# A change to a kernel

A Trainium2 kernel in Tile. Each change is traced through the code before it is run; then its result is given, and at the end why.

## The inputs

From the reference program:

~~~python
D_MODEL = 1024
BATCH = 1
SEQ = 512
DEPTH = 1
N_META = 16
EPS = 1e-6
NEG_INF = -1e30
MLA_HEADS = 16
Q_RANK = 256
KV_RANK = 128
NOPE_DIM = 64
ROPE_DIM = 32
V_DIM = 64
ROPE_THETA = 10000.0
Q_BLOCK = 128
SSM_HEADS = 16
SSM_HEAD_DIM = 64
D_INNER = SSM_HEADS * SSM_HEAD_DIM
SSM_GROUPS = 2
HEADS_PER_GROUP = SSM_HEADS // SSM_GROUPS
D_STATE = 64
CONV_WIDTH = 4
CONV_DIM = D_INNER + 2 * SSM_GROUPS * D_STATE
CHUNK = 128
N_EXPERT_GROUPS = 4
EXPERTS_PER_GROUP = 8
N_EXPERTS = N_EXPERT_GROUPS * EXPERTS_PER_GROUP
TOP_K = 2
D_EXPERT = 256
PROJ_SIZES = (Q_RANK, KV_RANK, ROPE_DIM, D_INNER, CONV_DIM, SSM_HEADS, D_MODEL, D_MODEL)
D_IN_PROJ = Q_RANK + KV_RANK + ROPE_DIM + D_INNER + CONV_DIM + SSM_HEADS + 2 * D_MODEL
kernel_name = "hybrid_mla_ssd_gated_hmoe"
~~~

The reference program's inputs, by name, type and shape:

~~~text
x: float32 [1, 512, 1024]
meta_tokens: float32 [16, 1024]
norm_mix: float32 [1, 1024]
w_in: float32 [1, 1024, 4784]
mla_q_norm: float32 [1, 256]
mla_w_uq: float32 [1, 256, 1536]
mla_kv_norm: float32 [1, 128]
mla_w_ukv: float32 [1, 128, 2048]
ssm_conv_w: float32 [1, 4, 1280]
ssm_conv_b: float32 [1, 1280]
ssm_dt_bias: float32 [1, 16]
ssm_a_log: float32 [1, 16]
ssm_d_skip: float32 [1, 16]
ssm_norm: float32 [1, 1024]
w_branch_attn: float32 [1, 1024, 1024]
w_branch_ssm: float32 [1, 1024, 1024]
w_out: float32 [1, 1024, 1024]
norm_ffn: float32 [1, 1024]
moe_w_group: float32 [1, 1024, 4]
moe_b_group: float32 [1, 4]
moe_w_expert: float32 [1, 1024, 32]
moe_b_expert: float32 [1, 32]
moe_w_gate: float32 [1, 32, 1024, 256]
moe_w_up: float32 [1, 32, 1024, 256]
moe_w_down: float32 [1, 32, 256, 1024]
norm_final: float32 [1024]
~~~

## The kernel

This version passes the check below. Parts that the changes do not touch are left out, as marked.

~~~python
from contextlib import ExitStack, contextmanager
import numpy as np
import concourse.bass as bass
import concourse.tile as tile
from concourse import mybir
from concourse._compat import with_exitstack
F32 = mybir.dt.float32
F32R = mybir.dt.float32r
BF16 = mybir.dt.bfloat16
I32 = mybir.dt.int32
U32 = mybir.dt.uint32
AF = mybir.ActivationFunctionType
ALU = mybir.AluOpType
AX = mybir.AxisListType
PSUM = bass.MemoryType.PSUM
T = 512
NM = 16
L = T + NM
D = 1024
KD = 8
# ... lines 21 to 35 left out
WB = 2
# ... lines 37 to 58 left out
def bcast_row(ap1d, n, parts=128):
    return bass.AP(tensor=ap1d.tensor, offset=ap1d.offset, ap=[[0, parts], [1, n]])
@with_exitstack
def hybrid_layer(ctx: ExitStack, tc, A, out):
# ... lines 63 to 65 left out
    sm = ctx.enter_context(tc.tile_pool(name="sm", bufs=2))
    big = ctx.enter_context(tc.tile_pool(name="big", bufs=1))
    front = ctx.enter_context(ExitStack())
    gr = front.enter_context(tc.tile_pool(name="gr", bufs=NR_))
# ... lines 70 to 73 left out
    wp = wx_.enter_context(tc.tile_pool(name="wp", bufs=2))
# ... lines 75 to 78 left out
    drp = ctx.enter_context(tc.tile_pool(name="drp", bufs=1, space=bass.MemoryType.DRAM))
    @contextmanager
    def in_order(*engines):
# ... lines 82 to 85 left out
        for i in traced[n:]:
            if any(i.engine == e.engine for e in engines):
                k = str(i.engine)
                if k in prev:
                    tc.add_manual_dep(i, prev[k], mybir.DependencyInfo(mybir.DependencyClass.NoSync,
                                                                       mybir.DependencyReason.DATA), reason="in_order")
# ... lines 92 to 96 left out
    def btile(name, dt=F32, n=L, tag="u"):
        t = big.tile([128, KD * L], dt, tag=tag, name=name, bufs=2 if tag == "u" else 1)
        return t[:, :KD * n].rearrange("p (k n) -> p k n", k=KD)
# ... lines 100 to 119 left out
    xin = btile("xin", n=T, tag="v").rearrange("p k n -> p (k n)").rearrange("p (b n) -> p b n", b=4)
    xt = [[xin[:, i, hh * 512:(hh + 1) * 512] for hh in range(2)] for i in range(4)] + [glist("xm", 2, n=T, p=gq)]
    gmix = glist("gmix", 2, n=T, p=gq)
    nc.sync.dma_start(xin[NM:, 0], A["x"][:128 - NM])
    nc.scalar.dma_start(xin[:NM, 0], A["meta"])
    nc.scalar.dma_start(cst[:, :128], A["cst"][:, :128])
    for hh in range(2):
        nc.gpsimd.dma_start(gmix[hh], bcast_row(A["gmix"][hh], T))
    def load_x(i):
        r = slice(i * 128 - NM, min(i * 128 - NM + 128, T))
        if i < 4:
            nc.sync.dma_start(xin[:, i], A["x"][r])
        else:
            for hh in range(2):
                nc.sync.dma_start(xt[4][hh][:NM], A["x"][r, hh * 512:(hh + 1) * 512])
# ... lines 135 to 146 left out
    uh, ul = btile("uh", F32R), btile("ul", F32R)
    ssq = sm.tile([128, 16], F32, tag="ssq", name="ssq", bufs=1)
    rst = sm.tile([128, 8], F32, tag="rst", name="rst", bufs=1)
    def u_rstd(i):
        p = 128 if i < 4 else NM
        junk = gq.tile([128, 2 * GW], BF16, tag="g", name="junk")[:p, :D]
# ... lines 153 to 158 left out
        rstd_small(rst[:p, i:i + 1], ssq[:p, i:i + 1], D, p)
# ... lines 160 to 170 left out
        if (i, hh) in gained:
# ... lines 172 to 177 left out
    def u_split(i, hh):
        p = 128 if i < 4 else NM
        t0 = i * 128
        kk = slice(hh * 4, hh * 4 + 4)
        split_into(uh[:, kk, t0:t0 + p], ul[:, kk, t0:t0 + p], pts.pop((i, hh)))
    last_load = [None]
    def load_w(src, name):
        t = wtile(name)
        last_load[0] = nc.sync.dma_start(t, src)
        return t
    def split_w(src, name, k, eng=dve):
        r = []
        for x in "hl":
            r.append(wp.tile([128, 1024], F32R, tag="w" + x, name=name + x, bufs=WB)
# ... lines 192 to 202 left out
    def proj_w(j):
        if j in wins:
            return wins.pop(j)
        if j % 2 == 0:
            chunk[0] = load_w(A["win"][j // 2], f"win{j // 2}").rearrange("p (k c) -> p k c", k=KD)
# ... lines 208 to 223 left out
    def rms_feat(srcs, rngs, n, tag, nf=(0, 0)):
        sqs = []
        for kk, parts in enumerate(srcs):
# ... lines 227 to 229 left out
            sqs.append(sq)
# ... lines 231 to 267 left out
    with in_order(act, dve, pool, pe, nc.sync):
# ... lines 269 to 294 left out
        nc.sync.dma_start(pv, A["pv"])
        nc.sync.dma_start(cst[:, 128:], A["cst"][:, 128:])
        nc.sync.dma_start(alog, bcast_row(A["alog"], H))
# ... lines 298 to 315 left out
    xs = btile("xs", tag="v")
    bT = gt("bT")
    cd = glist("cd", 2, n=T)
    def conv_tile(j):
        pj = first[1] if j == 8 else proj_full(3 + j if j < 8 else j - 7, f"xbc{j}")
        xp = gt("xp", n=3 + L)
        acc = gt("cacc")
# ... lines 323 to 325 left out
        act.activation(acc, xp[:, 3:], AF.Identity, scale=cwh[:, j * 4 + 3:j * 4 + 4], bias=cwh[:, 40 + j:41 + j])
        for i in (2, 1, 0):
            dve.scalar_tensor_tensor(acc, xp[:, i:i + L], cwh[:, j * 4 + i:j * 4 + i + 1], acc,
                                     op0=ALU.mult, op1=ALU.add)
        th = xp[:, 3:]
        act.activation(th, acc, AF.Tanh)
        if j < 8:
            dve.scalar_tensor_tensor(xs[:, j, :], th, 1.0, acc, op0=ALU.add, op1=ALU.mult)
        elif j == 8:
            dve.scalar_tensor_tensor(bT, th, 1.0, acc, op0=ALU.add, op1=ALU.mult)
        else:
            for g in range(2):
                for d_ in range(2):
                    dve.scalar_tensor_tensor(cd[g][d_ * 64:(d_ + 1) * 64], th[g * 64:(g + 1) * 64, NM:], 1.0,
                                             acc[g * 64:(g + 1) * 64, NM:], op0=ALU.add, op1=ALU.mult)
# ... lines 341 to 343 left out
    nc.gpsimd.dma_start(rope_k[:64], A["rope_k"])
# ... lines 345 to 426 left out
    def gate_z(j):
# ... lines 428 to 431 left out
        sz.append(tz)
# ... lines 433 to 436 left out
    def gate_ssm(j):
        pg = proj_x(22 + j, f"gs{j}")
        sg.append(gt("sg", n=T))
# ... lines 440 to 446 left out
    def ssd_a(c):
# ... lines 448 to 452 left out
        if c != 4:
            lm = g4("lm")
            for i in range(4):
                nc.sync.dma_start(lm[i], bass.AP(tensor=acd.tensor, offset=acd[c, i * 4].offset,
                                                 ap=[[0, 128], [128, 4], [1, 128]]))
            ce = g4("ce", 2)
            for e in range(2):
                for g in range(2):
                    nc.sync.dma_start(ce[g][e * 64:(e + 1) * 64],
                                      bass.AP(tensor=acd.tensor, offset=acd[c, g * 8 + e].offset,
                                              ap=[[0, 64], [256, 4], [1, 128]]))
        for hh in range(2):
# ... lines 465 to 467 left out
            hs = slice(hh * 8, hh * 8 + 8)
# ... lines 469 to 479 left out
        if c != 4:
# ... lines 481 to 487 left out
            for g in range(2):
                pcb = ps("pcb")
                r0 = slice(g * 64, (g + 1) * 64)
# ... lines 491 to 499 left out
    def ssd_b(c):
        n, t0, xdt, xdd, bdup, lm, ce, eal = st_.pop(c)
        prev, nxt = bd[c % 2], bd[0 if c == 4 else (c + 1) % 2]
        if c not in (3, 4):
            for g in range(2):
                for e in range(2):
                    r0 = slice(e * 64, (e + 1) * 64)
                    pool.tensor_tensor(nxt[g][r0, :, r0], prev[g][r0, :, r0],
                                       eal[r0, g][:, :, None].to_broadcast([64, 4, 64]), op=ALU.mult)
        if c != 3:
            for g in range(2):
# ... lines 511 to 513 left out
                for e in range(2):
                    r0 = slice(e * 64, (e + 1) * 64)
# ... lines 516 to 523 left out
                py = ps("py")
# ... lines 525 to 551 left out
    yh, yl = btile("yh", F32R, T, tag="v"), glist("yl", 8, F32R, T, gr)
# ... lines 553 to 557 left out
    for g in range(2):
        r = rms_feat([[yz[g * 4 + k]] for k in range(4)], [(0, T)], 512, f"y{g}", NFILL[g])
        for k in range(4):
            j = g * 4 + k
            dve.scalar_tensor_tensor(yz[j], yz[j], pvs("g_ssm", j), r[:, :T], op0=ALU.mult, op1=ALU.mult)
            split_into(yh[j], yl[j], yz[j])
    filler(99)
    ready, chunks = {}, {}
    def branch_load(wname, i):
        if (wname, i) not in chunks:
            chunks[wname, i] = load_w(A[wname][i], f"{wname}{i}").rearrange("p (k c) -> p k c", k=KD)
# ... lines 569 to 571 left out
    def branch_mms(pb_, wname, j, kk, oh, ol, last, parts="hl"):
# ... lines 573 to 576 left out
        for k in kk if "l" in parts else ():
            pe.matmul(pb_, wl[:, k], oh[k], start=False, stop=(k == last))
# ... lines 579 to 585 left out
    def branch_ssm(n):
        for j in range(bs[0], min(8, bs[0] + n)):
            pb_ = branch_tile("wbs", j, yh, yl)
# ... lines 589 to 592 left out
    wkv = load_w(A["wukv"], "wukv")
    vt = btile("vt", n=T).rearrange("p k n -> p (k n)").rearrange("p (b n) -> p b n", b=4)
    vm = glist("vm", 2, n=T)
    wk_ = [(gt("wkh", F32R, T), gt("wkl", F32R, T)) for _ in range(2)]
    with in_order(act, dve):
        kvh, kvl = split_w(wkv[:, D:], "wv", 2)
# ... lines 599 to 607 left out
    oh = btile("oh", F32R, T, tag="v")
# ... lines 609 to 611 left out
    nc.gpsimd.dma_start(amask, A["amask"])
    nc.gpsimd.dma_start(rq_c, A["rope_q"][0])
    nc.gpsimd.dma_start(rq_s, A["rope_q"][1])
    kq = btile("kq", F32R)
# ... lines 616 to 626 left out
    def load_wq(*which):
        t = wtile("wq").rearrange("p (i n) -> p i n", n=512)
        n = 0
        for c, i0, i1 in which:
            nc.sync.dma_start(t[:, n:n + i1 - i0], A[("wuq", "wuqr")[c]][i0:i1].rearrange("i p n -> p i n"))
# ... lines 632 to 635 left out
    def q_weights(c, i):
# ... lines 637 to 639 left out
        used.append(raw)
# ... lines 641 to 666 left out
    def prep(j):
        pq = ps("pq")
        q_mm(pq, wq2[j // 2], (j % 2) * 128)
        cc = slice(j % 4 * 128, (j % 4 + 1) * 128)
# ... lines 671 to 674 left out
        for e in range(2):
            r0 = slice(e * 64, (e + 1) * 64)
# ... lines 677 to 685 left out
            m0 = slice((h % 4) * 32, (h % 4 + 1) * 32)
# ... lines 687 to 714 left out
    def probs(h, h1=None):
# ... lines 716 to 719 left out
        for parts in ([0], [1], [2, 3, 4]):
# ... lines 721 to 724 left out
            for b in parts:
                q0, q1 = QB[b]
                n, w_ = (128 if b < 4 else NM), q1 - q0
                kb = slice(b * 128, b * 128 + n)
# ... lines 729 to 735 left out
                P.append(pb[:n, c0:c0 + w_])
# ... lines 737 to 762 left out
        return pl
    def spread_sums(j, pl):
        ls, l8 = spare[0] if j < 5 else gt("ls", n=T), sm.tile([128, 8], F32, tag="l8", name="l8", bufs=2)
        act.activation(ls, pl, AF.Copy)
        for e in range(2):
            nc.sync.dma_start(l8[e * 64:(e + 1) * 64], ls[e * 64:e * 64 + 1].rearrange("o (p n) -> o p n", n=8))
        return l8
    last_li = [None]
    def invert(j, l8):
        dve.reciprocal(l8, l8)
        lid = drp.tile([2, T], F32, name=f"lid{j}")
        nc.sync.dma_start(lid.rearrange("e (p n) -> (e p) n", n=8), l8)
        li = spare[1 + j % 2] if j < 5 else gt("li", n=T)
        for e in range(2):
            last_li[0] = nc.sync.dma_start(li[e * 64:(e + 1) * 64], bcast_row(lid[e], T, 64))
        return li
    def norm_mul(j):
        dve.tensor_mul(lis[j], pos.pop(j), lis[j])
    def norm_split(j):
        split_into(oh[j], ol[j], lis.pop(j))
    def invert_here(pl, *mid):
        li = gt("li", n=T)
        for i in range(4):
            dve.reciprocal(li[:, i * 128:(i + 1) * 128], pl[:, i * 128:(i + 1) * 128])
            if i < len(mid):
                mid[i]()
        return li
    branch_w("wbs", 0)
    load_wq((1, 0, 1), (0, 0, 1))
    rotw[0] = q_weights(1, 0)
    branch_ssm(BS[0])
    wq2[0] = q_weights(0, 0)
    rope(0)
    branch_ssm(BS[1])
    rope(1)
    rope_split(0)
    branch_ssm(BS[2])
    prep(0)
    branch_ssm(BS[3])
    find_max(0)
    branch_ssm(BS[4])
    put_max(0)
    find_max(1)
    branch_ssm(8)
    put_max(1)
    for n in range(2, 4):
        rope(n)
    rope_split(1)
    prep(1)
    spare += load_wq((0, 1, 4)) + load_wq((1, 1, 2))
# ... lines 813 to 820 stand in the diff
            h = 2 * j
            if j == 7:
                l8s[5] = spread_sums(5, row_sums(PP[5]))
            P0 = probs(h)
            if j < 7:
                find_max(h + 2)
            if j == 6:
                find_max(h + 3)
            if j - 3 in lis:
                norm_split(j - 3)
            if j < 7 and j - 2 in l8s:
                lis[j - 2] = invert(j - 2, l8s[j - 2])
            if j:
                pos[j - 1] = p_times_v(j - 1, PP[j - 1])
            if j == 6:
                put_max(h + 2)
            if j == 7:
                lis[5] = invert(5, l8s[5])
            PP[j] = P0, probs(h + 1)
            if j == 0:
                find_max(h + 3)
            if j < 6:
                put_max(h + 2)
            if j == 6:
                put_max(h + 3)
            if 0 < j < 6:
                find_max(h + 3)
            if j % 2 == 0 and j > 0:
                rope_split(j // 2 + 1)
            if j < 6:
                prep(j + 2)
            rope(j + 4)
            if j - 2 in lis and j < 7:
                norm_mul(j - 2)
            if 0 < j < 6:
                l8s[j - 1] = spread_sums(j - 1, row_sums(PP[j - 1]))
            if j < 6:
                put_max(h + 3)
            if j == 1:
                wq2[2] = q_weights(0, 2)
            if j == 3:
                wq2[3] = q_weights(0, 3)
        def sums_6():
            l8s[6] = spread_sums(6, row_sums(PP[6]))
        def inverse_6():
            lis[6] = invert(6, l8s[6])
        pos[7] = p_times_v(7, PP[7], dve, sums_6)
        branch_w("wba", 0, pool)
        norm_mul(5)
        pl7 = row_sums(PP[7])
        first_ba = [ps("pbr"), ps("pbr")]
        lis[7] = invert_here(pl7, inverse_6, lambda: norm_split(5))
        branch_w("wba", 1, pool)
        for j in KORD:
            norm_mul(j)
            norm_split(j)
        for parts, kk in (("h", range(5)), ("l", range(5)), ("hl", (5,)), ("hl", KORD)):
            for t in range(2):
# ... lines 879 to 895 stand in the diff
            k = slice(h * 4, h * 4 + 4)
            nc.sync.dma_start(gus[i][:, k], A["moe_gu"][e].rearrange("p (k n) -> p k n", k=KD)[:, k])
    def load_dn(e, parts=None):
        if e >= NE:
            return
        i = e % ND
        if i not in dns:
            dns[i] = mws[DN_AT[i]].tile([128, 2048], F32, tag=f"dn{i}", name=f"dn{i}", bufs=1).rearrange("p (k n) -> p k n", k=2)
        for c in parts or [slice(0, D)]:
            nc.sync.dma_start(dns[i][:, :, c], A["moe_dn"][e].rearrange("p (k n) -> p k n", k=2)[:, :, c])
    early.close()
    mws["0"] = ctx.enter_context(tc.tile_pool(name="mw0", bufs=1, reuse_waits="tile", side="right"))
    rx = ctx.enter_context(tc.tile_pool(name="rx", bufs=2, reuse_waits="tile", side="right"))
    with tc.issue_after(last_li[0].ins):
        branch_load("wba", 1)
        branch_load("wba", 2)
        load_gu(0)
        load_gu(1)
    wrt = rx.tile([128, 360], F32, tag="rx", name="wrt")
    wr, rbias = wrt[:, :320].rearrange("p (k c) -> p k c", k=KD), wrt[:, 320:360]
    for d_, s_ in ((wr, A["wr"]), (rbias, bcast_row(A["rb"], 40))):
        tc.keep_in_program_order(nc.gpsimd.dma_start(d_, s_))
    mhl = {}
    def m_part(x, half, k):
        if (x, half, k // 2) not in mhl:
            mhl[x, half, k // 2] = (gt(f"m{x}", F32R, T, (gl_, gp)[half])
                                    .rearrange("p (b k n) -> p b k n", b=2, k=2))
        return mhl[x, half, k // 2][:, :, k % 2]
    for j in range(8):
        pb_ = first_ba[j] if j < 2 else branch_tile("wba", j, oh, ol)
        mt = gt("mt", n=T)
        dve.scalar_tensor_tensor(mt, ga[j], 1.0, pb_, op0=ALU.add, op1=ALU.mult)
        dve.tensor_add(mt, mt, ms[j])
        for half in range(2):
            split_into(m_part("h", half, j), m_part("l", half, j),
                       mt[:, half * 256:(half + 1) * 256].rearrange("p (b n) -> p b n", b=2))
        if j == 6:
            with tc.issue_after(last_load[0].ins):
                load_gu(2)
                load_dn(0)
    h2 = btile("h2", n=T, tag="v").rearrange("p k n -> p (k n)").rearrange("p (b n) -> p b n", b=4)
    for b in range(4):
        nc.sync.dma_start(h2[:, b], A["x"][b * 128:(b + 1) * 128])
    def out_mm(po, b, k, wh, wl):
        mh, ml = (m_part(x, b // 2, k)[:, b % 2] for x in "hl")
        pe.matmul(po, mh, wh, start=(k == 0), stop=False)
        pe.matmul(po, mh, wl, start=False, stop=False)
        pe.matmul(po, ml, wh, start=False, stop=(k == 7))
    def out_add(po, b, dh):
        dd = slice(dh * 512, (dh + 1) * 512)
        dve.scalar_tensor_tensor(h2[:, b, dd], po, 0.5, h2[:, b, dd], op0=ALU.mult, op1=ALU.add)
    po_ = [ps("pout") for b in range(4)]
    for kh in range(4):
        if kh % 2 == 0:
            t = load_w(A["wout"][kh // 2], f"wo0{kh}").rearrange("p (k c) -> p k c", k=4)
# ... lines 951 to 957 left out
    for kh in range(2):
        t = load_w(A["wout"][2 + kh], f"wo1{kh}").rearrange("p (k c) -> p k c", k=4)
        for k in range(4):
            w1.append((gt("w1h", F32R, T), gt("w1l", F32R, T)))
# ... lines 962 to 965 left out
    load_gu(3)
# ... lines 967 to 985 left out
    def turn(b, hh, po=None):
# ... lines 987 to 990 left out
        for i in range(2):
            c = slice(i * 256, (i + 1) * 256)
            if po is not None and (two or i == 0):
                o = c if two else slice(0, 512)
# ... lines 995 to 998 left out
        nc.sync.dma_start(vd[b * 128:(b + 1) * 128, hh * 512:(hh + 1) * 512], h)
# ... lines 1000 to 1002 left out
        elif hh:
# ... lines 1004 to 1019 left out
    def norm_v(b):
# ... lines 1021 to 1023 left out
        dve.tensor_scalar(t, sq1, 4.0 / D, 4 * EPS, op0=ALU.mult, op1=ALU.add)
        pool.tensor_tensor(rs, t, mhalf[:, :1], op=ALU.pow)
        q = nc.scalar if b < 3 else nc.sync
        last_rs[0] = q.dma_start(vd[b * 128:(b + 1) * 128, D:D + 1], rs)
    oh12s, chosen = [], {}
    def choose(b0, b1):
        nb = b1 - b0
        units = []
        def rtile(shape, dt=F32):
# ... lines 1033 to 1036 left out
            else:
                u = [gt("ru", n=GW, p=gr), 0]
                units.append(u)
# ... lines 1040 to 1086 left out
        for b in range(nb):
            oh12s.append(ohc[:, b0 + b])
# ... lines 1089 to 1091 left out
    def weigh(b0):
# ... lines 1093 to 1098 left out
        dve.tensor_reduce(sg_, eg, axis=AX.X, op=ALU.add)
# ... lines 1100 to 1106 left out
        b1, ak, _, vw = chosen[b0][:4]
        for b in range(b0, b1):
            for b2 in range(b + 1):
                pe.matmul(rk[:, b * 36:(b + 1) * 36], trib if b2 == b else onesb, oh12s[b2],
                          start=(b2 == 0), stop=(b2 == b), skip_group_check=True)
        act.activation(rkg[:, b0:b1], ranks(b0, b1)[:, :, 32:], AF.Copy)
        for k in range(2):
            pool.tensor_tensor(vw[:, :, k, 1].rearrange("p b (g e) -> p b g e", g=4),
                               ak[:, :, k].rearrange("p b (g e) -> p b g e", g=4),
                               rkg[:, b0:b1, :, None].to_broadcast([128, b1 - b0, 4, 8]), op=ALU.mult)
    def ranks(b0, b1):
        return rk[:, b0 * 36:b1 * 36].rearrange("p (b e) -> p b e", e=36)
    def find_slots(b0):
        b1, ak, vt_, vw, wk, rt_, rkk, rr = chosen[b0][:8]
        nb = b1 - b0
        dve.tensor_mul(rt_, ak, ranks(b0, b1)[:, :, None, :32].to_broadcast([128, nb, 2, 32]))
        dve.tensor_reduce(rkk, rt_, axis=AX.X, op=ALU.add)
        dve.tensor_tensor(rr, io64[:, None, None, :].to_broadcast([128, nb, 2, 64]),
                          rkk[:, :, :, None].to_broadcast([128, nb, 2, 64]), op=ALU.is_equal)
    def place(b0, dst, v):
        b1, rr = chosen[b0][0], chosen[b0][7]
        for b in range(b0, b1):
            for k in range(2):
                for par in range(2):
                    x = chosen[b0][v][:, b - b0, k]
                    o = dst[par * 64:(par + 1) * 64, :16 if v == 2 else 32]
                    if v != 2:
                        o = o.rearrange("p (v e) -> p v e", v=2)
                    pe.matmul(o, rr[:, b - b0, k], x[..., par::2],
                              start=(b == 0 and k == 0), stop=(b == 3 and k == 1), skip_group_check=True)
    def overflow(b0):
        b1, ak, vt_, vw, wk, rt_, rkk, rr, wx = chosen[b0][:9]
        g4_ = chosen[b0][12][5]
        pool.tensor_tensor(g4_, ohc[:, b0:b1, 32:], rkg[:, b0:b1], op=ALU.mult)
        pool.tensor_tensor(g4_[:, :, :2], g4_[:, :, :2], g4_[:, :, 2:], op=ALU.add)
        pool.tensor_tensor(gk[:, b0:b1], g4_[:, :, 0], g4_[:, :, 1], op=ALU.add)
        pool.tensor_scalar(wx, rkk, CAP - 0.5, None, op0=ALU.is_gt)
        pool.tensor_scalar(g4_[:, :, 2], gk[:, b0:b1], GCAP - 0.5, None, op0=ALU.is_gt)
        pool.tensor_tensor(wx, wx, g4_[:, :, 2:3].to_broadcast([128, b1 - b0, 2]), op=ALU.add)
        pool.tensor_scalar(wx, wx, 0.5, None, op0=ALU.is_gt)
        pool.tensor_tensor(wx, wx, wk, op=ALU.mult)
        pool.tensor_tensor(rt_, ak, wx[:, :, :, None].to_broadcast([128, b1 - b0, 2, 32]), op=ALU.mult)
        pool.tensor_tensor(wrest.rearrange("p e b -> p b e")[:, b0:b1], rt_[:, :, 0], rt_[:, :, 1], op=ALU.add)
    def steps(g, n=99):
        for _, _ in zip(range(n), g):
            pass
    with in_order(pe):
        turn(0, 0)
        turn(1, 0)
        po0 = out_half(0, lambda: logits(0, 0), lambda: logits(1, 0), lambda: turn(2, 0))
# ... lines 1157 to 1163 stand in the diff
        po2 = out_half(2, lambda: (logits(3, 0), turn(1, 1, po1)), lambda: None, lambda: (logits(1, 1), norm_v(1)))
        c0, c2, c3 = choose(0, 2), choose(2, 3), choose(3, 4)
        steps(c0, 4)
        po3 = out_half(3, lambda: turn(2, 1, po2), lambda: (norm_v(2), steps(c0)), lambda: logits(2, 1))
        rank(0)
        steps(c2, C2)
        turn(3, 1, po3)
        norm_v(3)
        weigh(0)
        find_slots(0)
        steps(c2)
        weigh(2)
        logits(3, 1)
        rank(2)
        place(0, tb, 2)
        steps(c3, 2)
        find_slots(2)
        steps(c3)
        place(2, tb, 2)
        rank(3)
        for b in range(4):
            pe.matmul(rk[:, 144:176], onesb, oh12s[b][:, :32], start=(b == 0), stop=(b == 3), skip_group_check=True)
        find_slots(3)
        place(3, tb, 2)
        weigh(3)
        ovf, ovi = sm.tile([128, 1], F32, tag="sq1", name="ovf", bufs=4), cp.tile([128, 1], I32, name="ovi")
        dve.tensor_reduce(ovf, rk[:, 144:176], axis=AX.X, op=ALU.max)
        dve.tensor_scalar(ovi, ovf, CAP + 0.5, None, op0=ALU.is_gt)
        lpos = cp.tile([128, 16], F32, name="lpos")
        ovs = cp.tile([128, 1], F32, name="ovs")
        dve.tensor_scalar(ovs, ovf, CAP + 0.5, float(T), op0=ALU.is_gt, op1=ALU.mult)
        wsl, rsl = cp.tile([128, 16], F32, name="wsl"), cp.tile([128, 16], F32, name="rsl")
        idx = cp.tile([128, 16], I32, name="idx")
        dve.tensor_scalar(idx, tb[:, :16], float(NONE), None, op0=ALU.add)
        for b in (0, 2, 3):
            place(b, tw, 3)
        dve.tensor_scalar(wsl, tw[:, :16], 2.0, None, op0=ALU.mult)
        dve.tensor_copy(lpos, tw[:, 16:32])
    overflow(0)
    overflow(2)
    overflow(3)
    front.close()
    ev = ctx.enter_context(tc.tile_pool(name="ev", bufs=2, reuse_waits="tile"))
    mws["c"] = ctx.enter_context(tc.tile_pool(name="mwc", bufs=3, reuse_waits="tile", side="right"))
    mws["b"] = ctx.enter_context(tc.tile_pool(name="mwb", bufs=2, reuse_waits="tile", side="right"))
    mo = ctx.enter_context(tc.tile_pool(name="mo", bufs=2, reuse_waits="tile", side="right"))
# ... lines 1210 to 1222 stand in the diff
                                            bounds_check=T - 1, oob_is_err=False)
    flag = cp.tile([128, 1], F32, name="flag")
    with in_order(pool):
        for p in range(NX):
            gather(p)
# ... lines 1228 to 1239 stand in the diff
        nc.sync.dma_start(wrd.rearrange("e p b -> p e b"), wrest)
        for b in range(4):
            fv = fb.tile([128, D], F32, tag="fw", name="fv", bufs=3)
            nc.sync.dma_start(fv, vd[b * 128:(b + 1) * 128, :D])
            acc = ev.tile([128, D], F32, tag="yh", name="acc", bufs=1)
            dve.tensor_copy(acc, fv)
            dve.tensor_scalar(fv, fv, vq[:, 8 + b:9 + b], 2.0, op0=ALU.mult, op1=ALU.mult)
            fT = ev.tile([128, KD, 128], F32, tag="xT", name="fT", bufs=1)
            for hh in range(2):
                pt = ps("pfT")
                for k in range(4):
                    pe.transpose(pt[:, k * 128:(k + 1) * 128], fv[:, (hh * 4 + k) * 128:(hh * 4 + k + 1) * 128], ident)
                kk = slice(hh * 4, hh * 4 + 4)
                dve.tensor_mul(fT[:, kk], pt.rearrange("p (k n) -> p k n", k=4),
                               g_ffn[:, kk, None].to_broadcast([128, 4, 128]))
            with tc.For_i(0, NE, 1) as e:
                wb = fb.tile([128, 4], F32, tag="wb", name="wb")
                nc.sync.dma_start(wb, wrd[bass.ds(e, 1)].rearrange("o p b -> p (o b)"))
                fh = ev.tile([128, 256], F32, tag="th", name="fh", bufs=1).rearrange("p (f n) -> p f n", f=2)
                for f in range(2):
                    pp = []
                    for c in (f * 128, 256 + f * 128):
                        fw = fb.tile([128, KD, 128], F32, tag="fw", name="fw", bufs=3)
                        nc.sync.dma_start(fw, A["moe_gu"][bass.ds(e, 1)]
                                          .rearrange("o p (k n) -> p (o k) n", k=KD)[:, :, c:c + 128])
                        x = ps("pfu")
                        for k in range(KD):
                            pe.matmul(x[:, :128], fw[:, k], fT[:, k], start=(k == 0), stop=(k == KD - 1))
                        pp.append(x[:, :128])
                    act.activation(fh[:, f], pp[0], AF.Tanh, scale=0.5)
                    dve.scalar_tensor_tensor(fh[:, f], fh[:, f], 1.0, pp[0], op0=ALU.add, op1=ALU.mult)
                    dve.scalar_tensor_tensor(fh[:, f], fh[:, f], 0.5, pp[1], op0=ALU.mult, op1=ALU.mult)
                for hh in range(2):
                    c = slice(hh * 512, (hh + 1) * 512)
                    fd = fb.tile([128, 2, 512], F32, tag="fw", name="fd", bufs=3)
                    nc.sync.dma_start(fd, A["moe_dn"][bass.ds(e, 1)]
                                      .rearrange("o p (k n) -> p (o k) n", k=2)[:, :, c])
                    py_ = ps("pfy")
                    for f in range(2):
# ... lines 1279 to 1290 stand in the diff
    mws["e"] = ctx.enter_context(tc.tile_pool(name="mwe", bufs=1, reuse_waits="tile", side="right"))
    fence = drp.tile([128, 1], F32, name="fence")
    with tc.issue_after(nc.sync.dma_start(fence, flag).ins):
        for i in range(3, ND):
            if DN_AT[i] == "e":
                load_dn(i)
    xT, h_, y_ = {}, {}, {}
    def turn_x(p, hh):
        if p > 15:
            return
        if hh == 0:
            xT[p] = ev.tile([128, KD, 128], F32, tag="xT", name="xT", bufs=1)
        t = xT[p]
        pt = ps("pxT")
        for k in range(4):
            pe.transpose(pt[:, k * 128:(k + 1) * 128], xgs[p % NX][:, (hh * 4 + k) * 128:(hh * 4 + k + 1) * 128], ident)
        kk = slice(hh * 4, hh * 4 + 4)
        dve.tensor_mul(t[:, kk], pt.rearrange("p (k n) -> p k n", k=4),
                       g_ffn[:, kk, None].to_broadcast([128, 4, 128]))
        if hh == 0:
            return
        rh = xgs[p % NX][:, D:D + 1]
        dve.tensor_copy(rsl[:, p:p + 1], rh)
        dve.scalar_tensor_tensor(wsl[:, p:p + 1], wsl[:, p:p + 1], rh, rh, op0=ALU.mult, op1=ALU.mult)
        if p + NX < 16:
            gather(p + NX)
    def expert_gu(p):
        nf = 1 if p < 15 else 2
        gu = [ps("gu") for _ in range(nf)]
        th, hp = (ev.tile([128, 256], F32, tag=x, name=x, bufs=n) for x, n in (("th", 1), ("hp", 2)))
        h_[p] = hp
        n = 256 // nf
        for kh in range(2):
# ... lines 1324 to 1330 stand in the diff
                if kh:
                    c = slice(f * n, (f + 1) * n)
                    act.activation(th[:, c], gu[f][:, :n], AF.Tanh, scale=rsl[:, p:p + 1])
                    dve.scalar_tensor_tensor(hp[:, c], th[:, c], 1.0, gu[f][:, :n], op0=ALU.add, op1=ALU.mult)
                    dve.tensor_mul(hp[:, c], hp[:, c], gu[f][:, n:2 * n])
    hT_ = {}
    def expert_h(p, fs=(0, 1)):
        if 0 in fs:
            hT_[p] = ev.tile([128, 2, 128], F32, tag="hT", name="hT", bufs=1)
        pt = ps("phT")
        for f in fs:
            pe.transpose(pt[:, f * 128:(f + 1) * 128], h_[p][:, f * 128:(f + 1) * 128], ident)
        c = slice(fs[0] * 128, (fs[-1] + 1) * 128)
        act.activation(hT_[p].rearrange("p f n -> p (f n)")[:, c], pt[:, c], AF.Copy)
    def y_start(p):
        if p < 15:
            st = rx.tile([128, 360], F32R, tag="rx", name="st")[:, :GCAP]
            r = [ev.tile([128, D], F32R, tag="y" + x, name="y" + x, bufs=1) for x in "hl"]
        else:
            st, *r = (mo.tile([128, D + 1], F32R, tag=f"xg{i}", name=f"yx{i}", bufs=1)[:, :n] for i, n in enumerate((GCAP, D, D)))
        dve.tensor_scalar(st, iot, lpos[:, p:p + 1], None, op0=ALU.is_equal)
        y_[p] = st, *r
    yp = {}
    def y_mm(p, f, hh):
        if f == 0:
            yp[hh] = ps("y")
        for e in range(2):
            pe.matmul(yp[hh][e * 64:(e + 1) * 64], hT_[p][:, f, e * 64:(e + 1) * 64],
                      dns[(2 * p + e) % ND][:, f, hh * 512:(hh + 1) * 512],
                      start=(f == 0), stop=(f == 1), skip_group_check=True)
    def y_split(p, hh):
        _, yh_, yl_ = y_[p]
        c = slice(hh * 512, (hh + 1) * 512)
        act.activation(yh_[:, c], yp[hh], AF.Copy, scale=wsl[:, p:p + 1])
        dve.scalar_tensor_tensor(yl_[:, c], yp[hh], wsl[:, p:p + 1], yh_[:, c].bitcast(F32),
                                 op0=ALU.mult, op1=ALU.subtract)
    sums = {}
    def combine(p, hh, blocks=range(2)):
        st, yh_, yl_ = y_[p]
        c = cols(hh)
        for b in blocks:
            if p % 4 == 0:
                sums[b, hh] = ps("pc")
            for n, x in enumerate((yh_, yl_)):
                pe.matmul(sums[b, hh], st[:, b * 128:(b + 1) * 128], x[:, c], start=(n == 0 and p % 4 == 0),
                          stop=(n == 1 and p % 4 == 3), skip_group_check=True)
    def cols(hh):
        return slice(hh * 512, (hh + 1) * 512)
    gsrc, gdst = (cp.tile([128, 2, 4], I32, name=x) for x in ("gsrc", "gdst"))
    gtab = cp.tile([128, 4, 2, 4], BF16, name="gtab")
    rrg = ev.tile([128, D], F32R, tag="yl", name="rrg", bufs=1)[:, :T].bitcast(BF16).rearrange("p (b n) -> p b n", b=4)
    gw = cp.tile([128, 2, 2, 4], F32, name="gw")
    def group_tables():
        goh = ohc[:, :, 32:]
        for b in range(4):
            dve.tensor_scalar(rrg[:, b], iot, gk[:, b:b + 1], None, op0=ALU.is_equal)
        dve.tensor_scalar(gtab[:, :, 0], goh, ic[:, 104:105], None, op0=ALU.mult)
        dve.tensor_mul(gtab[:, :, 1], goh, ic[:, 105:109, None].to_broadcast([128, 4, 4]))
    pg = ps("pg")[:, :16].rearrange("p (b v g) -> p b v g", b=2, v=2)
    def group_places():
        for h in range(2):
            for b in range(4):
                pe.matmul(pg[:, h], rrg[:, b, h * 128:(h + 1) * 128], gtab[:, b], start=(b == 0), stop=(b == 3),
                          skip_group_check=True)
    def group_lists():
        dve.tensor_scalar(gw[:, :, 0], pg[:, :, 0], 0.5, NONE + 1.0, op0=ALU.is_lt, op1=ALU.mult)
        dve.tensor_copy(gw[:, :, 1], pg[:, :, 1])
        dve.scalar_tensor_tensor(gw[:, :, 1], pg[:, :, 0], -1.0, gw[:, :, 1], op0=ALU.add, op1=ALU.add)
# ... lines 1399 to 1405 stand in the diff
                                         bounds_check=2 * T - 1, oob_is_err=False)
    fq = sm.tile([128, 16], F32, tag="fq", name="fq", bufs=1)
    def add(b, hh):
        r = res[b][:, cols(hh)]
        dve.tensor_add(r, r, sums[b, hh])
        act.activation(sums[b, hh], r, AF.Square, scale=D ** -0.5, accum_out=fq[:, 2 * b + hh:2 * b + hh + 1])
    def norm(b):
        r = fq[:, 8 + b:9 + b]
        dve.scalar_tensor_tensor(r, fq[:, 2 * b:2 * b + 1], EPS, fq[:, 2 * b + 1:2 * b + 2], op0=ALU.add, op1=ALU.add)
# ... lines 1415 to 1443 stand in the diff
                    for f in range(2):
# ... lines 1445 to 1453 stand in the diff
                expert_h(p, (1,))
                y_mm(p, 0, 1)
                for hh in range(2):
                    y_mm(p, 1, hh)
                    y_split(p, hh)
                combine(p - 1, 1, (1,))
            for e in range(2 * p + ND, min(2 * p + ND + 2, 30)):
                load_dn(e)
            if 2 * p + ND + 1 in (31, 32):
                for c in LC:
                    load_dn(30, [c])
                    load_dn(31, [c])
# ... lines 1466 to 1475 stand in the diff
                for b in range(2):
# ... lines 1477 to 1489 stand in the diff
    kr = 384 + PAIRED
    misc = np.concatenate([kr, kr.reshape(16, 2)[:, ::-1].ravel(), np.arange(2720, 2736), np.full(48, -1)])
    cols = [misc, np.arange(2464, 2720), np.arange(1440, 2464), np.arange(256, 384), np.arange(0, 256), np.arange(416, 1440),
            np.arange(3760, 4784), np.arange(2736, 3760)]
    return np.concatenate(cols)
def constants():
    c = np.zeros((128, NCST), np.float32)
    def put(name, a, p=128):
        c[:p, CST[name][0]:CST[name][0] + a.shape[1]] = a
    i = np.arange(128)
    put("ident", np.eye(128, dtype=np.float32))
    put("tri", (i[:, None] <= i[None, :]).astype(np.float32))
    put("mask_s", np.where(i[None, :] >= i[:, None], 0.0, NEG).astype(np.float32))
    put("before", (i[:, None] < i[None, :]).astype(np.float32))
    put("ic", np.concatenate([np.tile(np.arange(4, dtype=np.float32), (128, 1)),
                              np.tile(np.arange(32, dtype=np.float32), (128, 1)),
                              np.tile(np.where(np.arange(64) < CAP, np.arange(64), -1).astype(np.float32), (128, 1)),
                              (i[:, None] + 128 * np.arange(4)[None, :] - NONE).astype(np.float32),
                              (i[:, None] + 1).astype(np.float32),
                              np.tile(128 * np.arange(4, dtype=np.float32), (128, 1))], 1))
    put("ones", np.ones((128, 128), np.float32))
    return c
def rope_tables():
    inv = np.float32(10000.0) ** (-np.arange(0, 32, 2, dtype=np.float32) / np.float32(32))
    ang = (np.arange(L, dtype=np.float32)[:, None] * inv[None, :]).astype(np.float32)
    co, si = np.cos(ang).T, np.sin(ang).T
    rk = np.concatenate([np.concatenate(p)[PAIRED] for p in ((co, co), (-si, si))])
    scale = np.float32(96 ** -0.5)
    rq = np.stack([np.tile(rk[i * 32:(i + 1) * 32, NM:], (4, 1)) for i in range(2)]) * scale
    return rk, rq
def causal_mask():
    i = np.arange(128)
    m = np.zeros((128, L), np.float32)
    m[:, L - 128:] = np.where(i[None, :] <= i[:, None], 0.0, NEG)
    return m
def lay_out(inp):
    g = {k: np.asarray(v) for k, v in inp.items()}
    f = np.float32
    r = {"x": g["x"][0], "meta": g["meta_tokens"], "cst": constants()}
    pvm = np.zeros((128, NPV), f)
    def put(name, a, p0=0):
        a = np.asarray(a, f)
        pvm[p0:p0 + a.shape[0], PV[name][0]:PV[name][0] + a.shape[1]] = a
    put("g_mix", g["norm_mix"][0].reshape(8, 128).T)
    put("g_q", g["mla_q_norm"][0].reshape(2, 128).T)
    put("g_kv", g["mla_kv_norm"][0].reshape(1, 128).T)
    put("conv_w", g["ssm_conv_w"][0].reshape(4, 10, 128).transpose(2, 1, 0).reshape(128, 40))
    put("conv_b", g["ssm_conv_b"][0].reshape(10, 128).T)
    put("dt_b", g["ssm_dt_bias"][0][:, None], 64)
    put("d_skip", np.repeat(g["ssm_d_skip"][0].reshape(8, 2).T, 64, 0))
# ... lines 1540 to 1559 left out
    gu = np.concatenate([g["moe_w_gate"][0], g["moe_w_up"][0]], -1)
    r["moe_gu"] = gu.reshape(NE, 8, 128, 512).transpose(0, 2, 1, 3).reshape(NE, 128, 4096)
    r["moe_dn"] = g["moe_w_down"][0].reshape(NE, 2, 128, 1024).transpose(0, 2, 1, 3).reshape(NE, 128, 2048)
    wr = np.concatenate([g["moe_w_group"][0], np.zeros((D, 4), f), g["moe_w_expert"][0]], -1)
    r["wr"] = wr.reshape(8, 128, 40).transpose(1, 0, 2)
    r["rb"] = np.concatenate([g["moe_b_group"][0], np.full(4, NEG, f), g["moe_b_expert"][0]])
    r["g_fin"] = g["norm_final"]
    r["iota"] = np.arange(T, dtype=f)
    return {k: np.ascontiguousarray(v, dtype=f) for k, v in r.items()}
def kernel(**inputs):
# ... lines 1570 to 1577 left out
    out = nc.dram_tensor("out_0_dram", (T, D), F32, kind="ExternalOutput").ap()
# ... lines 1579 to 1581 left out
    return r.results[0]["out_0_dram"].reshape(1, T, D)
~~~

## The check

Each version is built for the chip and then run in the instruction-level simulator with its race detector on. The run must end, and the outputs must be finite and agree with the reference within bounds. A version can fail by a data race, a semaphore race, a deadlock, NaN or inf, wrong values, a read of memory that it has not written, or a refusal by the build. The simulator fills memory that was never written with NaN and refuses most reads of bytes that still belong to an earlier tile. Tile gives a tile its slot at its first write; tiles of one tag take their slots in the order in which the code first writes them, while other ready work may be reordered; a deadlock over slots is found when the kernel is built. The race detector takes semaphore waits and drains, with what follows from them, as order. Queue order serves between TensorE's matmuls and transposes, except in the row-tile case below; on another engine it does not order a compute instruction's write after an earlier compute instruction's read, whatever the distance. It also counts as data races, when nothing orders them, two engines on one PSUM bank and 32-partition quadrant, reads included; two matmuls from different row tiles of one tiling mode into one bank and quadrant; and two Pool instructions in which different Q7 cores both read or both write the same 16 partitions, the cores being counted from each operand's start partition. A wait on an engine's compute instruction covers its earlier compute instructions. Most reads of SBUF or PSUM bytes last written under another tensor's name are refused, padding included.

## Change 1, to the kernel above

~~~diff
--- before.py
+++ after.py
@@ -813,8 +813,9 @@
     used.clear()
     wq2[1], rotw[1] = q_weights(0, 1), q_weights(1, 1)
     vd = drp.tile([2 * T, D + 1], F32, name="vd")
-    nc.sync.dma_start(vd[T:, :D], A["x"])
-    nc.sync.dma_start(vd[T:, D:], A["x"][:, :1])
+    with tc.issue_after(last_load[0].ins):
+        nc.sync.dma_start(vd[T:, :D], A["x"])
+        nc.sync.dma_start(vd[T:, D:], A["x"][:, :1])
     PP, pos, l8s, lis = {}, {}, {}, {}
     with in_order(pe, act, dve):
         for j in range(8):
@@ -879,17 +880,20 @@
                 branch_mms(first_ba[t], "wba", t, kk, oh, ol, KORD[1], parts)
     gus, dns, mws = {}, {}, {}
     NR, ND = 6, 7
-    GU_AT = "uu" + "0" + "a" + "d" + "b"
+    GU_AT = "uu" + "0" + "a" + "d" + "b" + "v"
+    EV = 4
     DN_AT = "0aadcee"
+    def place_of(e):
+        return NR if e == EV else (e - (e > EV)) % NR
     def load_gu(e, parts=(0, 1)):
         if e >= NE:
             return
-        i = e % NR
+        i = place_of(e)
         w = GU_AT[i]
         if i in gus:
             pass
-        elif w == "u":
-            gus[i] = btile(f"gu{i}", n=T)
+        elif w in "uv":
+            gus[i] = btile(f"gu{i}", n=T, tag=w)
         else:
             gus[i] = mws[w].tile([128, 4096], F32, tag=f"gu{i}", name=f"gu{i}", bufs=1).rearrange("p (k n) -> p k n", k=KD)
         for h in parts:
@@ -1157,7 +1161,7 @@
         po1 = out_half(1, lambda: (logits(2, 0), turn(0, 1, po0)), lambda: turn(3, 0), lambda: (logits(0, 1), norm_v(0)))
         glx.close()
         mws["d"] = ctx.enter_context(tc.tile_pool(name="mwd", bufs=1, reuse_waits="tile", side="right"))
-        load_gu(4)
+        load_gu(5)
         for i in range(3, ND):
             if DN_AT[i] == "d":
                 load_dn(i)
@@ -1210,13 +1214,12 @@
     xgs = [mo.tile([128, D + 1], F32, tag=f"xg{i}", name=f"xg{i}", bufs=1) for i in range(NX)]
     for x in xgs:
         pool.memset(x, 0.0)
-    load_gu(5)
+    load_gu(6)
+    load_gu(EV)
     with tc.issue_after(last_rs[0].ins):
         for i in range(3, ND):
             if DN_AT[i] == "c":
                 load_dn(i)
-    fin = btile("fin", n=T, tag="v").rearrange("p k n -> p (k n)")
-    res, gfin = [fin[:, b * (D + 1):(b + 1) * (D + 1)] for b in range(2)], fin[:, 2 * D + 2:3 * D + 2]
     def gather(p):
         return nc.gpsimd.indirect_dma_start(out=xgs[p % NX], out_offset=None, in_=vd[:T],
                                             in_offset=bass.IndirectOffsetOnAxis(ap=idx[:, p:p + 1], axis=0),
@@ -1228,12 +1231,13 @@
         pool.memset(flag, 0.0)
     iot = rx.tile([128, 360], F32, tag="rx", name="iot")[:, :GCAP]
     nc.sync.dma_start(iot, bcast_row(A["iota"], GCAP))
-    nc.sync.dma_start(gfin, bcast_row(A["g_fin"], D))
-    for x in res:
-        pool.memset(x, 0.0)
+    stores = []
     def put_rows(places, rows):
-        nc.gpsimd.indirect_dma_start(out=out, out_offset=bass.IndirectOffsetOnAxis(ap=places, axis=0),
-                                     in_=rows, in_offset=None, bounds_check=T - 1, oob_is_err=False)
+        i = nc.gpsimd.indirect_dma_start(out=out, out_offset=bass.IndirectOffsetOnAxis(ap=places, axis=0),
+                                         in_=rows, in_offset=None, bounds_check=T - 1, oob_is_err=False).ins
+        for j in stores:
+            tc.declare_no_dep(i, j, reason="rows of other tokens")
+        stores.append(i)
     over = nc.values_load(ovi[0:1, 0:1], min_val=0, max_val=1)
     with tc.If(over > 0), tc.tile_pool(name="fb", bufs=1, side="right") as fb:
         wrd = drp.tile([NE, 128, 4], F32, name="wrd")
@@ -1279,12 +1283,13 @@
                         pe.matmul(py_, fh[:, f], fd[:, f], start=(f == 0), stop=(f == 1))
                     dve.scalar_tensor_tensor(acc[:, c], py_, wb[:, b:b + 1], acc[:, c], op0=ALU.mult, op1=ALU.add)
             nc.sync.dma_start(vd[T + b * 128:T + (b + 1) * 128, :D], acc)
-            yo = ev.tile([128, D], F32, tag="yl", name="yo", bufs=1)
+            yo, go = ev.tile([128, D], F32, tag="yl", name="yo", bufs=1), fb.tile([128, D], F32, tag="fw", name="go", bufs=3)
+            nc.sync.dma_start(go, bcast_row(A["g_fin"], D))
             fs, fi = fb.tile([128, 2], F32, tag="fs", name="fs"), fb.tile([128, 1], I32, tag="fi", name="fi")
             act.activation(yo, acc, AF.Square, scale=D ** -0.5, accum_out=fs[:, 0:1])
             dve.tensor_scalar(fs[:, 1:2], fs[:, 0:1], EPS, None, op0=ALU.add)
             pool.tensor_tensor(fs[:, 1:2], fs[:, 1:2], mhalf[:, :1], op=ALU.pow)
-            dve.scalar_tensor_tensor(yo, acc, fs[:, 1:2], gfin, op0=ALU.mult, op1=ALU.mult)
+            dve.scalar_tensor_tensor(yo, acc, fs[:, 1:2], go, op0=ALU.mult, op1=ALU.mult)
             dve.scalar_tensor_tensor(fs[:, 0:1], gk[:, b:b + 1], GCAP - 0.5, tok1[:, b:b + 1], op0=ALU.is_gt, op1=ALU.mult)
             dve.tensor_scalar(fi, fs[:, 0:1], float(NONE), None, op0=ALU.add)
             put_rows(fi, yo)
@@ -1324,7 +1329,7 @@
             for f in range(nf):
                 for k in range(kh * 4, kh * 4 + 4):
                     for e in range(2):
-                        r, w = slice(e * 64, (e + 1) * 64), gus[(2 * p + e) % NR][:, k]
+                        r, w = slice(e * 64, (e + 1) * 64), gus[place_of(2 * p + e)][:, k]
                         if nf > 1:
                             w = w.rearrange("p (g f n) -> p g f n", g=2, f=nf)[:, :, f]
                         pe.matmul(gu[f][r, :2 * n], xT[p][:, k, r], w, start=(k == 0), stop=(k == KD - 1), skip_group_check=True)
@@ -1399,7 +1404,12 @@
         dve.tensor_add(gdst, gw[:, :, 0], gw[:, :, 1])
         dve.tensor_scalar(gw[:, :, 1], gw[:, :, 1], ovs, None, op0=ALU.add)
         dve.tensor_add(gsrc, gw[:, :, 0], gw[:, :, 1])
+    res = []
     def group_rows(g):
+        if g == 0:
+            fin = btile("fin", n=T, tag="v").rearrange("p k n -> p (k n)")
+            res.extend([*(fin[:, b * (D + 1):(b + 1) * (D + 1)] for b in range(2)), fin[:, 2 * D + 2:3 * D + 2]])
+            nc.sync.dma_start(res[2], bcast_row(A["g_fin"], D))
         for b in range(2):
             nc.gpsimd.indirect_dma_start(out=res[b], out_offset=None, in_=vd,
                                          in_offset=bass.IndirectOffsetOnAxis(ap=gsrc[:, b, g:g + 1], axis=0),
@@ -1415,29 +1425,31 @@
         pool.tensor_tensor(r, r, mhalf[:, :1], op=ALU.pow)
     def scale(g, b):
         x = res[b][:, :D]
-        dve.scalar_tensor_tensor(x, x, fq[:, 8 + b:9 + b], gfin, op0=ALU.mult, op1=ALU.mult)
+        dve.scalar_tensor_tensor(x, x, fq[:, 8 + b:9 + b], res[2], op0=ALU.mult, op1=ALU.mult)
         put_rows(gdst[:, b, g:g + 1], x)
     LC = [slice(0, 512), slice(512, 1024)]
     with in_order(act, dve, pe, pool, nc.sync):
         for hh in range(2):
             turn_x(0, hh)
         for p in range(16):
-            g, last = p // 4, p % 4 == 3
+            g = p // 4
             expert_gu(p)
             for h in range(2):
-                for e in range(2 * p + NR, 2 * p + NR + 2):
-                    load_gu(e, (h,))
+                for e in (2 * p, 2 * p + 1):
+                    if e != EV:
+                        load_gu(e + NR + (e < EV), (h,))
             if p < 15:
                 turn_x(p + 1, 0)
                 turn_x(p + 1, 1)
                 if p == 0:
                     group_tables()
-                if p:
+                else:
+                    combine(p - 1, 0, (1,))
                     combine(p - 1, 1, (0,))
                 expert_h(p)
                 if p == 0:
                     group_places()
-                if p:
+                else:
                     combine(p - 1, 1, (1,))
                 y_start(p)
                 for hh in range(2):
@@ -1445,9 +1457,11 @@
                         y_mm(p, f, hh)
                     y_split(p, hh)
                     if p and p % 4 == 0:
-                        add(hh, 1)
+                        for b, h in ([(1, 1)] if hh else [(1, 0), (0, 1)]):
+                            add(b, h)
             else:
                 y_start(p)
+                combine(p - 1, 0, (1,))
                 expert_h(p, (0,))
                 combine(p - 1, 1, (0,))
                 y_mm(p, 0, 0)
@@ -1466,10 +1480,9 @@
             if p == 0:
                 group_lists()
             if p < 15:
-                combine(p, 0)
-            if last and p < 15:
-                for b in range(2):
-                    add(b, 0)
+                combine(p, 0, (0,))
+            if p % 4 == 3 and p < 15:
+                add(0, 0)
             if p and p % 4 == 0:
                 for b in range(2):
                     norm(b)
@@ -1477,13 +1490,11 @@
                     scale(g - 1, b)
             if p % 4 == 2:
                 group_rows(g)
-        for hh in range(2):
-            for b in range(2):
+        for b in (1, 0):
+            for hh in range(2):
                 combine(15, hh, (b,))
                 add(b, hh)
-                if hh:
-                    norm(b)
-        for b in range(2):
+            norm(b)
             scale(3, b)
 PAIRED = np.arange(32).reshape(2, 16).T.ravel()
 def win_columns():
~~~

### Trace

1. The hunks in order.
 - The `vd[T:]` fills go under `issue_after(last_load[0].ins)`.
 - `GU_AT` gains "v", and `EV = 4` and `place_of` map experts to places. `load_gu` can now take a `btile` of tag "v".
 - `load_gu(4)` becomes `load_gu(5)`. `load_gu(5)` becomes `load_gu(6)` plus `load_gu(EV)`. The early `fin`, `res`, `gfin` go away.
 - The `gfin` load and `for x in res: pool.memset(x, 0.0)` are removed. `put_rows` declares no dependency between stores into `out`.
 - The fallback gets its own `go`, tag "fw".
 - `expert_gu` indexes `gus[place_of(..)]`.
 - `group_rows(0)` allocates `fin` in tag "v" and loads `res[2]`.
 - `scale` uses `res[2]`. The refill, `combine` and `add` order changes, and so does the tail.

2. `vd[T:]` fills. Both write DRAM rows 512..1023, columns 0..1023 and 1024. `last_load[0]` is set by every earlier `load_w`, so `.ins` exists. The added edge points back to an earlier sync DMA, so no cycle arises. Tile still orders the later `vd` gathers behind both writes.

3. Expert places. `place_of(0..3)` = 0..3, `place_of(4)` = 6, `place_of(5)` = 4, `place_of(6)` = 5, `place_of(7)` = 6 % 6 = 0. The initial loads are 0, 1, 2, 3, 5, 6, 4, so each of the seven places is filled once. Place 4 is "d", opened just before `load_gu(5)`. Place 5 is "b", opened before `load_gu(6)`. Place 6 is "v", the seventh letter of `GU_AT`.

4. Refill by hand. At p=0, e=0 loads 0+6+1 = 7 into place 0, and e=1 loads 8 into place 1. At p=1, 9 and 10 go to places 2 and 3. At p=2, e=4 is skipped, and e=5 loads 11 with 10 % 6 = 4, the place of 5. At p=3, e=6 loads 12 with 11 % 6 = 5, the place of 6. e=7 loads 13 with 12 % 6 = 0. At p=12, e=24 loads 30 and e=25 loads 31. At p=13, 32 is stopped by `if e >= NE: return`. Every expert from 7 to 31 is loaded once, into the place its reader names.

5. Could tag "v", one slot, lock up? The order is `h2`, `gu6` (expert 4), `fin`. `h2` is read by `turn`, all before `load_gu(EV)`. Expert 4 is last read in `expert_gu(2)`. `fin` is first written in `group_rows(0)`, called at the end of p=2 after that read. The sync queue puts the `res[2]` load after the p=2 refills, none of which waits on `fin`. No cycle. `3 * D + 2` = 3074 floats fits the 4096 of the tile.

6. Who writes `res[0]` and `res[1]` before their first read? Previously two memsets did, then the gathers. Now only `indirect_dma_start(out=res[b], ..., bounds_check=2 * T - 1, oob_is_err=False)` writes them, and it skips rows whose index is out of range. Are there such rows? `combine` makes two blocks of 128 places per group, so four groups hold 1024 places for 512 tokens. At least 512 places are empty on every input.

7. Index of an empty place: `pg[:, :, 0]` is 0, so `gw[:, :, 0]` = NONE + 1. `gw[:, :, 1]` becomes 0 - 1 + 0 = -1, and their sum is NONE. Without overflow `ovs` is 0, so `gsrc` = NONE. The value of `NONE` is in left-out lines. It must exceed T - 1 = 511, since `gather` and `put_rows` use it to skip at bound T - 1. If it is 1024 or more, the row is skipped here too. Only a value in 512..1023 would land on a filled row of `vd[T:]`. The removed memset would have been needless in that case, so its presence speaks for a skipped row.

8. Consequence. At p=3, `add(0, 0)` runs `dve.tensor_add(r, r, sums[b, hh])` with `r = res[0][:, :512]` over all 128 partitions. Group 0's places above its count were never written under `fin`; they hold expert 4's weights under another tensor's name. A group with 256 tokens would fill both blocks, but four groups cannot all do so. `res[1]` is worse for a typical group of about 128: nearly all of its rows are skipped. The values would be finite and their output rows dropped by `gdst`, but the read itself is refused.

9. Could the gather count as writing all of `res[b]`? That depends on how a skipped row is recorded, which the Trainium skill does not say. If the whole operand counts, the stores of step 10 come under the same suspicion.

10. `tc.declare_no_dep(i, j)` drops the order among stores to `out`. The Trainium skill's DMA page states that two DMAs through one engine are not ordered, so the two stores of one group really are unordered. By rows actually written they are disjoint, since each token sits in one group place and empty ones go to NONE. By whole operand they would be a race. The source tile `x` keeps its dependencies with the next `group_rows`.

11. `combine` split. Block 1 of half 0 for pair p-1 now runs in step p before `y_start(p)`, so `y_[p-1]` is still live. At p=15 it runs after `y_start(15)`, which uses the `mo` tiles, not "yh"/"yl". `add(0,0)` follows `combine(3,0,(0,))` at p=3. At p=4, `combine(3,0,(1,))` and both half-1 calls precede `add(1,0)`, `add(0,1)`, `add(1,1)`. The new `sums[0,0]` is made at the end of p=4, and `norm` follows. In the tail, each `norm(b)` follows both of its `add` calls.

12. Fallback `go`: [128, 1024] F32 matches tag "fw", three buffers, and is written by its DMA before the multiply.

13. Weighing. Expert placement, slots and PSUM accumulation close. What stays open is the lost initialisation of `res`. With skipped rows it is met at the first `add(0, 0)` or, if group 0 fills block 0 but not block 1, at `add(1, 0)`. The forecast is a refused read of bytes still belonging to expert 4's tile. The unordered stores are a second, lesser risk.

Verdict before the run: it reads memory that it has not written, or goes out of bounds (chance of passing: 36 in 100).

### Result

The version passed the check.

## Why change 1 passed

A near version read memory that it had not written, or went out of bounds:

~~~text
RuntimeError: Attempt to read data for sbuf tensor fq_5842 (id: 655) accessed memory that's uninitialized
~~~

From that version to this one:

~~~diff
--- before.py
+++ after.py
@@ -1458,6 +1458,6 @@
                     y_split(p, hh)
                     if p and p % 4 == 0:
-                        for b in range(2 - hh):
-                            add(b if hh else 1 - b, hh if hh else b)
+                        for b, h in ([(1, 1)] if hh else [(1, 0), (0, 1)]):
+                            add(b, h)
             else:
                 y_start(p)
~~~

The easiest place to break is the bookkeeping of `add`. `norm(b)` reads `fq[:, 2 * b:2 * b + 1]` and `fq[:, 2 * b + 1:2 * b + 2]`, so each group needs all four (b, hh) pairs first. For group 0, `add(0, 0)` runs at p=3. At p=4, `([(1, 1)] if hh else [(1, 0), (0, 1)])` supplies the other three, after `combine(p - 1, 0, (1,))` and both half-1 calls have closed their sums. `fq` columns 0 to 3 are then written before `norm`.

The near version's loop gives `add(1, 0)`, `add(0, 1)` for hh=0 and `add(0, 1)` again for hh=1. `add(1, 1)` never runs, so column 3 is unwritten when `norm(1)` reads it, which is the message about `fq`. The deciding rule, no read of unwritten memory, comes from the message.

Dropping the memsets of `res` also passed. Likely the checker counts the gather as writing its whole `out`; no run isolates this. By the code, a skipped row keeps finite old data in its own partition, `add`, `norm` and `scale` work row by row, and `put_rows` drops that row at `NONE`.

On a chip. No chip run of this version is shown, and a pass in the simulator leaves that open.

The trace in hindsight. Step 8 went wrong: "the read itself is refused". It took skipped gather rows as unwritten under `fin`, though step 9 then admitted that the recording of a skipped row was unknown. Step 7 leaned on "The removed memset would have been needless in that case", but a removed line is no proof of need. What the printed code did show is that stale rows cannot reach `out`: the arithmetic stays within each partition and `gdst` is `NONE` for an empty place. That settles the values, not the checker's accounting, so the forecast should have stayed open instead of resting on a refusal.

Step 10's second risk was not reported in the passing version; its argument of disjoint rows, one place per token, is the sound part. Step 11 listed the right four `add` calls but never tied them to the `fq` columns that `norm` reads, the place where the near version failed.

To carry over. When accumulation steps are spread over loop trips, list every (block, half) pair written before the reader and match each to the column it fills. When an initialisation before a bounds-checked gather goes, separate whether skipped rows can reach the output from how the checker records them.
